# A change to a kernel

A Trainium2 kernel in raw Bass. Each change is traced through the code before it is run; then its result is given, and at the end why.

## The inputs

From the reference program:

~~~python
D_MODEL = 1024
BATCH = 1
SEQ = 256
DEPTH = 4
N_MIXERS = 3
N_FOX_LAYERS = (DEPTH + 2) // 3
N_HGRN_LAYERS = (DEPTH + 1) // 3
N_CONV_LAYERS = DEPTH // 3
FOX_HEADS = 16
FOX_HEAD_DIM = D_MODEL // FOX_HEADS
FOX_BLOCK = 128
FOX_IN_WIDTH = 3 * D_MODEL + FOX_HEADS
FORGET_BIAS_INIT = 1.0
HGRN_EXPAND = 128
HGRN_HEADS = D_MODEL // HGRN_EXPAND
HGRN_KEY_DIM = HGRN_EXPAND
HGRN_VAL_DIM = D_MODEL // HGRN_HEADS
HGRN_KEY_WIDTH = HGRN_HEADS * HGRN_KEY_DIM
HGRN_VAL_WIDTH = HGRN_HEADS * HGRN_VAL_DIM
HGRN_IN_WIDTH = 2 * HGRN_KEY_WIDTH + 2 * HGRN_VAL_WIDTH
HGRN_CHUNK = 64
CONV_WIDTH = 3
N_GROUPS = 4
EXPERTS_PER_GROUP = 8
N_EXPERTS = N_GROUPS * EXPERTS_PER_GROUP
TOP_K = 2
EXPERT_DIM = 256
DEEPNORM_ALPHA = (2 * DEPTH) ** 0.25
DEEPNORM_BETA = (8 * DEPTH) ** -0.25
LN_EPS = 1e-5
RMS_EPS = 1e-6
kernel_name = 'hybrid_fox_hgrn2_shortconv_hmoe_deepnorm'
_drawn_inputs = setup_inputs
def setup_inputs(seed: int = 0) -> dict:
    key = jax.random.key(seed)
    ks = jax.random.split(key, 22)
    d = D_MODEL
    return {
        'x': _normal(ks[0], (BATCH, SEQ, d), 1.0),
        'ln_mix_g': 1.0 + _normal(ks[1], (DEPTH, d), 0.02),
        'ln_mix_b': _normal(ks[2], (DEPTH, d), 0.02),
        'ln_ffn_g': 1.0 + _normal(ks[3], (DEPTH, d), 0.02),
        'ln_ffn_b': _normal(ks[4], (DEPTH, d), 0.02),
        'fox_w_in': _normal(ks[5], (N_FOX_LAYERS, d, FOX_IN_WIDTH), d ** -0.5),
        'fox_b_f': FORGET_BIAS_INIT + _normal(ks[6], (N_FOX_LAYERS, FOX_HEADS), 0.1),
        'fox_w_out': _normal(ks[7], (N_FOX_LAYERS, d, d), d ** -0.5 * DEEPNORM_BETA),
        'hgrn_w_in': _normal(ks[8], (N_HGRN_LAYERS, d, HGRN_IN_WIDTH), d ** -0.5),
        'hgrn_lb_logits': _normal(ks[9], (DEPTH, HGRN_KEY_WIDTH), 0.1),
        'hgrn_norm_g': 1.0 + _normal(ks[10], (N_HGRN_LAYERS, HGRN_VAL_DIM), 0.02),
        'hgrn_w_out': _normal(ks[11], (N_HGRN_LAYERS, HGRN_VAL_WIDTH, d), HGRN_VAL_WIDTH ** -0.5 * DEEPNORM_BETA),
        'conv_w_in': _normal(ks[12], (N_CONV_LAYERS, d, 3 * d), d ** -0.5),
        'conv_w': _normal(ks[13], (N_CONV_LAYERS, CONV_WIDTH, d), CONV_WIDTH ** -0.5),
        'conv_w_out': _normal(ks[14], (N_CONV_LAYERS, d, d), d ** -0.5 * DEEPNORM_BETA),
        'moe_w_group': _normal(ks[15], (DEPTH, d, N_GROUPS), d ** -0.5),
        'moe_b_group': _normal(ks[16], (DEPTH, N_GROUPS), 0.01),
        'moe_w_expert': _normal(ks[17], (DEPTH, d, N_EXPERTS), d ** -0.5),
        'moe_b_expert': _normal(ks[18], (DEPTH, N_EXPERTS), 0.01),
        'moe_w_gate': _normal(ks[19], (DEPTH, N_EXPERTS, d, EXPERT_DIM), d ** -0.5),
        'moe_w_up': _normal(ks[20], (DEPTH, N_EXPERTS, d, EXPERT_DIM), d ** -0.5),
        'moe_w_down': _normal(ks[21], (DEPTH, N_EXPERTS, EXPERT_DIM, d), EXPERT_DIM ** -0.5 * DEEPNORM_BETA),
    }
def setup_inputs(seed=0):
    import zlib
    import numpy as np
    out = dict(_drawn_inputs(seed))
    spreads = {}
    factors = {'fox_b_f': 3.877,
     'hgrn_lb_logits': 6.402,
     'hgrn_norm_g': 7.12,
     'moe_b_group': 8.0,
     'moe_b_expert': 8.0}
    for name, (base, spread) in spreads.items():
        noise = np.random.default_rng([zlib.crc32(name.encode()), seed]).standard_normal(out[name].shape)
        drawn = base * np.exp(spread * noise) if base else spread * noise
        out[name] = __import__('jax').numpy.asarray(drawn.astype(out[name].dtype))
    for name, factor in factors.items():
        out[name] = (out[name] * factor).astype(out[name].dtype)
    return out
~~~

## The kernel

This version passes the check below. Parts that the changes do not touch are left out, as marked.

~~~python
import math
from contextlib import ExitStack
import numpy as np
import concourse.bass as bass
from concourse import mybir
F32 = mybir.dt.float32
I32 = mybir.dt.int32
ACT = mybir.ActivationFunctionType
ALU = mybir.AluOpType
AX = mybir.AxisListType.X
P = 128
D = 1024
KD = D // P
T = 256
TC = T // P
DEPTH = 4
HEADS, HD = 16, 64
HH, HK = 8, 128
CW = 3
NG, EG = 4, 8
NE = NG * EG
ED = 256
FC = ED // P
HB = 512
NH = D // HB
# ... lines 26 to 34 left out
UNIT = 4096
RING = 6
EARLY = 5
SLOTS = RING + EARLY + 1
PARTS = 4
# ... lines 40 to 42 left out
KINDS = [layer % 3 for layer in range(DEPTH)]
# ... lines 44 to 50 left out
def slot_plan():
    at, nth, held = {}, {}, [0] * SLOTS
    order = list(range(RING))
    e0, e1, e2, e3, e4, last = range(RING, SLOTS)
# ... lines 55 to 74 left out
def constants():
# ... lines 76 to 92 left out
    parts["ident"] = np.eye(P)
# ... lines 94 to 96 left out
        n += a.shape[1]
    tables = np.concatenate(spans[:SUMMED] + [i > j] + [sum(masks[:DIRECT + 1])] + masks[DIRECT + 1:], 1).astype(np.float32)
    return np.concatenate([np.asarray(a, np.float32) for a in parts.values()], 1), at, tables
CONST, CONST_AT, TABLES = constants()
MIXER_TABLES = CONST_AT["iota"][0]
SHARED = KD * T + MIXER_TABLES + KD * (NG + NE)
MOE_SCRATCH = UNIT - SHARED
EARLY_AT = 4960
# ... lines 105 to 110 stand in the diff
SEVEN = [("v", 0), ("fg", 1), ("g", 1), ("i", 1), ("v", 3)]
class Fills:
    def __init__(self):
        self.no, self.bank, self.drains = {}, {}, {}
        self.of = {"A": 0, "V": 0}
        self.user, self.before = {}, {}
    def add(self, key, bank, drainers):
        self.no[key] = len(self.no) + 1
        self.bank[key], self.drains[key] = bank, []
        for d in drainers:
            self.of[d] += 1
            self.drains[key].append((d, self.of[d]))
        self.before[key] = self.user.get(bank)
        self.user[bank] = key
    def mark(self, name, banks):
        self.before[name] = [self.user[b] for b in banks if b in self.user]
# ... lines 127 to 130 left out
def plan():
    f = Fills()
    turn = [0]
    def rot(n, base=0):
        turn[0] += 1
        return base + turn[0] % n
    def transposed_x(j):
        for c, half in X_ORDER(j):
            f.add(("xT", j, c, half), rot(4), X_DRAINS(j, c, half))
    def seven(name, l, between=lambda: None):
        banks = {at: rot(8) for at in "xwzv"}
        for p, at, drainer in PRODUCTS:
            if p == 3:
                between()
            f.add((name, l, p), banks[at], drainer)
    transposed_x(-1)
    for l in range(DEPTH):
        kind = KINDS[l]
        if kind == 0:
            for name, drainer in (("q", "A"), ("k", "V")):
                for m in range(4):
                    f.add((name, l, m), rot(8), drainer)
                if name == "q":
# ... lines 154 to 172 stand in the diff
                f.add(("lb", l, h), rot(8), "A")
            for m in range(4):
                f.add(("q", l, m), rot(8), "A")
            for c in range(TC):
                for half in range(2):
                    f.add(("kT", l, c, half), rot(8), "A")
            for name in "gi":
                seven(name, l)
            for h in range(HH):
                for b in range(3):
                    f.add(("E", l, h, b), b, "A")
                if h:
                    f.add(("X", l, h - 1), 3, "A")
                    for c in range(TC):
                        f.add(("sc", l, h - 1, c), 4 + c, "V")
# ... lines 188 to 215 left out
FILLS = plan()
def build(nc, a, out):
    with ExitStack() as ctx:
        def sb(name, shape, dt=F32):
            return ctx.enter_context(nc.sbuf_tensor(name, shape, dt))
        def sem(name):
            return ctx.enter_context(nc.semaphore(name))
# ... lines 223 to 226 left out
        memory = sb("memory", [P, SHARED + EARLY_AT + EARLY * UNIT])
        work = memory[:, SHARED:]
        extra = work[:, O_AT + TC * D:]
# ... lines 230 to 232 left out
        psum = ctx.enter_context(nc.psum_tensor("psum", [P, 8, HB], F32))
# ... lines 234 to 237 left out
        ident, ones, tri, strict = (table(n) for n in ("ident", "ones", "tri", "strict"))
        ln_eps = table("eps")
        alpha_i, causal, iota, rev = (table(n) for n in ("alpha", "causal", "iota", "rev"))
        def region(t, at, shape):
            n = int(np.prod(shape))
            v = t[:, at:at + n]
            if len(shape) == 1:
                return v
            names = "abcd"[:len(shape)]
            spec = f"p ({' '.join(names)}) -> p {' '.join(names)}"
            return v.rearrange(spec, **{k: s for k, s in zip(names[:-1], shape[:-1])})
        xT = region(memory, 0, [KD, T])
        w_router = region(memory, KD * T + MIXER_TABLES, [KD, NG + NE])
        qa = region(work, 0, [HEADS, T])
        ka = region(work, 4096, [HEADS, T])
        v_sb = region(work, 8192, [TC, D])
        o_sb = region(work, O_AT, [TC, D])
        cum = region(work, O_AT, [2, T])
        lf = region(work, O_AT + 512, [TC, HEADS])
        lf_t = region(work, O_AT + 544, [TC, HEADS])
# ... lines 258 to 269 stand in the diff
        oT = region(work, 0, [KD, T])
        affine = region(work, EARLY_AT, [2, D])
        qT = region(work, 0, [HH, T])
        kT = region(work, 2048, [HH, T])
        fg = region(work, 4096, [TC, D])
        i_sb = region(work, 6144, [TC, D])
        sg_sb = region(work, 8192, [TC, D])
        lbs = region(work, O_AT, [2, D])
        lb_diag = region(work, 6144, [KD, P])
        tables = region(work, TABLES_AT, [TABLES.shape[1]])
        spans = tables[:, 0:(SUMMED + 1) * P]
        masks = tables[:, (SUMMED + 1) * P:]
        qk = region(extra, 0, [2, TC, NL, P])
        scT = region(extra, 4096, [2, 3, P])
        square = region(extra, 4864, [TC, P])
# ... lines 285 to 331 left out
        const_in, b_in, w_r_in, wf_in, taps_in, lb_in, cum_in, norm_in = (
            sem(n) for n in ("const_in", "b_in", "w_r_in", "wf_in", "taps_in", "lb_in", "cum_in", "norm_in"))
        x_in = [sem(f"x_in{c}") for c in range(TC)]
        affine_in, last_in, tables_in, spans_in, soon_in = (sem(n) for n in ("affine_in", "last_in", "tables_in", "spans_in", "soon_in"))
        unit_in = [sem(f"unit_in{s}") for s in range(SLOTS)]
        part_in, half_in = [sem(f"part_in{s}") for s in range(1, PARTS)], sem("half_in")
        unit_used, half_ready = sem("unit_used"), sem("half_ready")
        pair_gathered, pair_ready = sem("pair_gathered"), sem("pair_ready")
        bank_filled = sem("bank_filled")
        drained_by = {"A": sem("drained_act"), "V": sem("drained_dve")}
        x_ready, z_ready = [sem(f"x_ready{c}") for c in range(TC)], sem("z_ready")
        nmr_ready, last_ready = sem("nmr_ready"), sem("last_ready")
        var_ready, seed_ready = sem("var_ready"), sem("seed_ready")
        ones_set = sem("ones_set")
# ... lines 346 to 352 stand in the diff
        sg_ready, qd_ready, kd_ready, ssq_ready, on_ready = (
            sem(n) for n in ("sg_ready", "qd_ready", "kd_ready", "ssq_ready", "on_ready"))
        ssqe_ready, rms_seed = sem("ssqe_ready"), sem("rms_seed")
        on_soon, pool_step = sem("on_soon"), sem("pool_step")
        odd_ready, level_picked = sem("odd_ready"), sem("level_picked")
        pad_set, y_conv = sem("pad_set"), sem("y_conv")
        dge_ready, ege_ready, picked_ready, most_ready = (sem(n) for n in ("dge_ready", "ege_ready", "picked_ready", "most_ready"))
        rank_ready = sem("rank_ready")
        MOE = ("sel_ready", "gathered", "xw_ready", "silu_ready", "h_ready", "hT_filled", "hT_ready",
               "y0_ready", "y1_ready", "sel_made")
        first = {n: sem(f"{n}_1") for n in MOE}
        more = {n: sem(f"{n}_n") for n in MOE + ("combined", "shifted")}
        first["unit_used"], more["unit_used"] = unit_used, sem("unit_used_n")
        more_in = [sem(f"more_in{s}") for s in range(RING)]
        out_written = sem("out_written")
        def spare(sems):
            return FREE if sems is more else 0
        def filled(key):
            return bank_filled, FILLS.no[key]
        def drained(key, part=-1):
            engine, count = FILLS.drains[key][part]
            return drained_by[engine], count
        def nmr_count(j, c):
            return 3 * (j // 2) + (c + 1 if j % 2 == 0 else TC + 1)
        def bank(key, n=HB, at=0):
            return psum[:, FILLS.bank[key], at:at + n]
# ... lines 379 to 403 left out
        def _(sp):
            def load(at, *unit):
                if unit == ("mix", 0, 0):
                    for s in range(PARTS):
                        cols = slice(s * UNIT // PARTS, (s + 1) * UNIT // PARTS)
                        sp.dma_start(slot(*unit)[:, cols], a["units"][at][:, cols]).then_inc(
                            part_in[s - 1] if s else unit_in[SLOT_OF[unit]], 16)
                elif unit[0] == "moe" and unit[2] == NQ * QU - 1:
                    for j in range(FC):
                        cols = slice(j * UNIT // FC, (j + 1) * UNIT // FC)
                        sp.dma_start(slot(*unit)[:, cols], a["units"][at][:, cols]).then_inc(
                            half_in if j else unit_in[SLOT_OF[unit]], 16)
                else:
                    sp.dma_start(slot(*unit), a["units"][at]).then_inc(unit_in[SLOT_OF[unit]], 16)
            def mixer(l):
                for m in range(MIX_UNITS[KINDS[l]]):
                    if m >= RING:
                        sp.wait_ge(*mix_used(l, m - RING))
                    elif l:
                        before = [v for v in range(NQ * QU) if SLOT_OF["moe", l - 1, v] == SLOT_OF["mix", l, m]][-1]
                        sp.wait_ge(*moe_used(l - 1, before))
                    load(MIX_AT[l] + m, "mix", l, m)
                    if l and m == RING - 1:
                        sp.wait_ge(*moe_used(l - 1, NQ * QU - 1))
                        sp.dma_start(mixer_tables, a["const"][:, 0:MIXER_TABLES]).then_inc(tables_in, 16)
                        if KINDS[l] == 1:
                            sp.dma_start(tables, a["tables"]).then_inc(spans_in, 16)
            def first_load(l, v):
                s = SLOT_OF["moe", l, v]
                if s == SLOTS - 1:
                    sp.wait_ge(residual_made, l + 1)
                    sp.dma_start(slot("moe", l, v)[:, 0:KD * T], a["units"][MOE_AT[l] + v][:, 0:KD * T]).then_inc(soon_in, 16)
                    sp.wait_ge(*filled(("rank", l)))
# ... lines 437 to 448 stand in the diff
                    sp.wait_ge(*moe_used(l - 1, NQ * QU - 1))
            def experts(l):
                for v in range(NQ * QU):
                    if v < SLOTS:
                        first_load(l, v)
                    else:
                        sp.wait_ge(*moe_used(l, v - SLOTS))
                    if v != SLOTS - 1:
                        load(MOE_AT[l] + v, "moe", l, v)
            def load_quad(l, q, u, to, into):
                sp.dma_start(to, a["units"][bass.ds(q * QU + (MOE_AT[l] + u), 1)].rearrange("n p c -> p (n c)")).then_inc(into, 16)
            def experts_more(l, runs):
                sp.wait_ge(unit_used, NQ * QU * (l + 1))
                with sp.Fori(0, NW - 1) as w:
                    with sp.Fori(0, NQ) as q:
                        sp.wait_ge(more["unit_used"], runs * (MORE * QU) + w * (NQ * QU) + q * QU + FREE)
                        for u in range(QU):
                            load_quad(l, q, u, ring[:, u, :], more_in[u])
            sp.dma_start(const[:], a["const"][:, MIXER_TABLES:]).then_inc(const_in, 16)
            for c in range(TC):
                sp.dma_start(x[:, c, :], a["x"][0, c * P:(c + 1) * P, :]).then_inc(x_in[c], 16)
            runs = 0
            for l in range(DEPTH):
# ... lines 472 to 474 left out
                sp.wait_ge(more["unit_used"], runs * (MORE * QU) + FREE)
# ... lines 476 to 480 left out
        def _(pool):
# ... lines 482 to 495 left out
            def step(ins):
                steps[0] += 1
                ins.then_inc(pool_step, 1)
                pool.wait_ge(pool_step, steps[0])
            def norm_soon(l):
# ... lines 501 to 509 left out
                pool.wait_ge(*drained(("pv", l, SOON - 1)))
                for c in range(TC):
                    o = o_sb[:, c, 0:SOON * HK].rearrange("p (h v) -> p h v", v=HK)
                    nc.gpsimd.tensor_tensor(o, o, rms[:, c, 0:SOON].unsqueeze(2).to_broadcast([P, SOON, HK]), ALU.mult).then_inc(on_soon, 1)
            pool.dma_start(affine_t[:].rearrange("p j g k -> p (j g k)"), a["affine"]).then_inc(affine_in, 16)
            for l in range(DEPTH):
# ... lines 516 to 526 left out
                pool.dma_start(w_router[:, :, 0:NG], a["moe_w_group"][l].rearrange("(k p) c -> p k c", p=P)).then_inc(w_r_in, 16)
                pool.dma_start(w_router[:, :, NG:], a["moe_w_expert"][l].rearrange("(k p) c -> p k c", p=P)).then_inc(w_r_in, 16)
                if l:
                    pool.wait_ge(x_ready[1], 4 * l)
                if kind == 0:
                    nc.gpsimd.memset(qa[64:66, :, :], 1.0).then_inc(ones_set, 1)
                    pool.wait_ge(*drained(("f", l)))
                    nc.gpsimd.memset(ka[64:66, :, :], 1.0).then_inc(ones_set, 1)
                    pool.wait_ge(ones_set, 2 * (j + 1))
# ... lines 536 to 541 stand in the diff
                    for h in range(HH):
                        fours = lambda t: t.rearrange("p c (b r) -> p c b r", r=4)
                        k, f = (t[:, h, :].rearrange("p (c t) -> p c t", c=TC) for t in (kT, fT))
                        e = fours(qk[:, h % 2, :, TWO, :])
                        if h >= 2:
                            pool.wait_ge(*filled(("sc", l, h - 2, TC - 1)))
                        nc.gpsimd.tensor_tensor(e[:, :, :, 0], fours(k)[:, :, :, 0], fours(f)[:, :, :, 1], ALU.mult)
                        nc.gpsimd.tensor_copy(e[:, :, :, 1], fours(k)[:, :, :, 1])
                        pool.wait_ge(*drained(("E", l, h, 2)))
                        for i, m in enumerate(LEVELS[:SUMMED]):
# ... lines 552 to 561 left out
        def _(pe):
# ... lines 563 to 565 left out
            def free(key):
                before = FILLS.before[key]
                for b in before if isinstance(before, list) else [before] if before else []:
                    for part in range(len(FILLS.drains[b])):
                        pe.wait_ge(*drained(b, part))
# ... lines 571 to 573 left out
            def transposes(key, parts):
                free(key)
                for i, t in enumerate(parts):
                    last = nc.tensor.transpose(bank(key, P, i * P), t, ident)
# ... lines 578 to 588 left out
            def weights_unit(l, n, name, m0):
                pe.wait_ge(*landed("mix", l, n))
                w = slot("mix", l, n).rearrange("p (s k c) -> p s k c", s=HB // P, k=KD)
                for m in range(2):
                    key = (name, l, m0 + m)
                    free(key)
                    for s in range(2):
                        if (l, n) == (0, 0) and 2 * m + s:
                            pe.wait_ge(part_in[2 * m + s - 1], 16)
                        for k in range(KD):
# ... lines 599 to 601 left out
                            last = nc.tensor.matmul(bank(key, T, s * T), w[:, 2 * m + s, k, :], xT[:, k, :],
                                                    start=(k == 0), stop=(k == KD - 1))
                    last.then_inc(bank_filled, 1)
            def seven_products(l, n, name, sums, parts, between=None):
# ... lines 606 to 614 left out
                for p, at, _ in PRODUCTS:
# ... lines 616 to 625 left out
                    for k in range(KD // 2):
                        if n == 0 and p in (1, 2):
                            wait_xT(2 * l - 1, 0, (KD // 2) * (p - 1) + k)
                        last = nc.tensor.matmul(bank(key), tokens[:, k, :], weights[:, k, :],
                                                start=(k == 0 and p not in (6, 7, 3)), stop=(k == KD // 2 - 1), skip_group_check=True)
                    last.then_inc(bank_filled, 1)
            def residual(chunks=range(TC)):
                for c in chunks:
                    for k in range(KD):
# ... lines 635 to 641 stand in the diff
                    w = slot("mix", l, n).rearrange("p (k c) -> p k c", k=KD)
                    for part in [range(KD // 2), range(KD // 2, KD)] if between and h == 0 else [range(KD)]:
                        if between and h == 0 and part[0]:
                            between()
                        for c in range(TC):
# ... lines 647 to 652 stand in the diff
                                last.then_inc(z_ready, 1)
                    if h == 0:
                        last.then_inc(half_ready, 1)
            def o_transposes(l, c, half):
                transposes(("oT", l, c, half), [o_sb[:, c, (4 * half + i) * P:(4 * half + i + 1) * P] for i in range(4)])
            def attention(l, j):
                for m in range(2):
                    weights_unit(l, m, "q", 2 * m)
                key = ("f", l)
                free(key)
                pe.wait_ge(wf_in, 32 * (j + 1))
                for c in range(TC):
                    for k in range(KD):
                        last = nc.tensor.matmul(bank(key, HEADS, c * HEADS), xT[:, k, c * P:(c + 1) * P], wf[:, k, :],
                                                start=(k == 0), stop=(k == KD - 1))
                last.then_inc(bank_filled, 1)
# ... lines 669 to 674 left out
                nc.tensor.matmul(psum[0:HEADS, FILLS.bank[key], 0:T], lf[:, 0, :],
                                 mixer_tables[:, CONST_AT["tri"][0]:CONST_AT["ones"][1]], start=True, stop=False)
                nc.tensor.matmul(psum[0:HEADS, FILLS.bank[key], P:T], lf[:, 1, :], tri,
                                 start=False, stop=True).then_inc(bank_filled, 1)
                def scores(h):
                    key = ("S", l, h)
                    free(key)
                    nc.tensor.matmul(bank(key, P), qa[0:66, h, 0:P], ka[0:66, h, 0:P], start=True, stop=True)
                    nc.tensor.matmul(bank(key, T, P), qa[0:66, h, P:T], ka[0:66, h, :],
                                     start=True, stop=True).then_inc(bank_filled, 1)
                def first_scores():
                    pe.wait_ge(*drained(("q", l, 3)))
                    pe.wait_ge(*drained(("k", l, 3)))
                    pe.wait_ge(cum_in, 32 * (j + 1))
# ... lines 689 to 730 stand in the diff
                pe.wait_ge(tables_in, 16 * (l + 1))
                for h in range(NH):
                    free(("lb", l, h))
                    nc.tensor.matmul(bank(("lb", l, h)), ones, lb_diag.rearrange("p m k -> p (m k)")[:, h * HB:(h + 1) * HB],
                                     start=True, stop=True).then_inc(bank_filled, 1)
                for m in range(2):
                    weights_unit(l, 2 + m, "q", 2 * m)
                for c in range(TC):
# ... lines 739 to 744 left out
                pe.wait_ge(*drained(("q", l, 3)))
                pe.wait_ge(log_ready, 4)
                pe.wait_ge(spans_in, 16)
                for h in range(HH + 2):
                    if h < HH:
                        lfh = [fg[:, c, h * P:(h + 1) * P] for c in range(TC)]
                        for c in range(TC):
                            key = ("E", l, h, c)
                            free(key)
                            nc.tensor.matmul(bank(key), lfh[c], spans[:, 0:HB], start=True, stop=True).then_inc(bank_filled, 1)
# ... lines 755 to 759 left out
                    if 1 <= h <= HH:
# ... lines 761 to 767 left out
                        for c in range(TC):
# ... lines 769 to 775 left out
                            for i, m in enumerate(LEVELS[:DIRECT]):
                                for b in range(P // (2 * m)):
                                    at = 2 * m * b
                                    last = nc.tensor.matmul(psum[at:at + m, FILLS.bank[key], at + m:at + 2 * m],
# ... lines 780 to 785 left out
                        for c in range(TC):
                            last = nc.tensor.matmul(bank(key, P, c * P), kT[:, g, c * P:(c + 1) * P],
# ... lines 788 to 827 left out
            def gather_blocks(par, blocks, to, at=0):
                for i, k in enumerate(blocks):
                    for c in range(TC):
                        last = nc.tensor.matmul(psum[:, to, (at + i) * P:(at + i + 1) * P], x[:, c, k * P:(k + 1) * P], sel[:, par, c, :],
# ... lines 832 to 841 left out
            def quad(sems, n, par, slots, ahead, last_quad, first_quad=False):
                pe.wait_ge(sems["h_ready"], n + FREE)
                for u in range(GU):
# ... lines 845 to 853 left out
                    for kk in range(KD // GU):
                        k = u * (KD // GU) + kk
                        for e in range(QE):
                            rows = slice(W * e, W * (e + 1))
                            last = nc.tensor.matmul(psum[rows, 0, :].rearrange("p (t f) -> p t f", t=2),
# ... lines 859 to 870 left out
                for c in range(TC):
                    last = nc.tensor.transpose(psum[:, 3, (FC + c) * P:(FC + c + 1) * P], selg[:, par, c, :], ident)
# ... lines 873 to 877 left out
                def down(h):
# ... lines 879 to 882 left out
                    for j in range(FC):
                        if j and h == NH - 1 and last_quad and sems is first:
                            pe.wait_ge(half_in, 16 * (n // NQ + 1))
                        for e in range(QE):
                            rows = slice(W * e, W * (e + 1))
                            last = nc.tensor.matmul(psum[rows, 2 + h, :], hT[:, j, rows], w[:, e, j],
                                                    start=(j == 0), stop=(j == FC - 1))
                    last.then_inc(sems["unit_used"], 1)
                def combine(h):
                    pe.wait_ge(sems[("y0_ready", "y1_ready")[h]], n + (1 + FREE))
                    for c in range(TC):
                        last = nc.tensor.matmul(psum[:, 4 + NH * c + h, :], hT[:, FC + c, :], y_sb[:, h * HB:(h + 1) * HB],
# ... lines 895 to 900 left out
                if last_quad:
# ... lines 902 to 904 left out
                    last = combine(1)
                else:
                    for h in range(NH):
                        down(h)
                        last = combine(h)
# ... lines 910 to 926 left out
            for l in range(DEPTH):
# ... lines 928 to 935 left out
                for c in range(TC):
# ... lines 937 to 939 left out
                    for k in (0, 1, 4, 5, 2, 3, 6, 7):
                        wait_xT(2 * l, c, k)
                        last = nc.tensor.matmul(bank(("logits", l), NG + NE, c * 64), xT[:, k, c * P:(c + 1) * P],
# ... lines 943 to 945 left out
                    last = residual([c])
# ... lines 947 to 966 left out
        def _(act):
            steps = [0]
            def step(ins):
                steps[0] += 1
                ins.then_inc(act_step, 1)
                act.wait_ge(act_step, steps[0])
            def drain(key, dst, src, func=ACT.Copy, **kw):
                act.wait_ge(*filled(key))
                nc.scalar.activation(dst, src, func, **kw).then_inc(drained_by["A"], 1)
# ... lines 976 to 990 left out
            def o_drains(l, parts):
                for c, half in parts:
                    key = ("oT", l, c, half)
                    drain(key, oT[:, 4 * half:4 * half + 4, c * P:(c + 1) * P], bank(key).rearrange("p (k t) -> p k t", k=4))
# ... lines 995 to 1027 left out
            def attention(l, j):
                act.wait_ge(lfz_ready, j + 1)
                step(nc.scalar.activation(lf_t, lf_z, ACT.Abs))
                step(nc.scalar.activation(lf_t, lf_t, ACT.Exp, scale=-1.0))
                nc.scalar.preload_act_table_set("natural_log")
                nc.scalar.activation(lf_t, lf_t, ACT.Ln, bias=1.0).then_inc(lfe_ready, 1)
                nc.scalar.preload_act_table_set("natural_log_exp_and_others")
                for m in range(4):
                    key = ("q", l, m)
                    act.wait_ge(*filled(key))
                    for s in range(2):
                        ins = nc.scalar.activation(qa[0:HD, 4 * m + s:4 * m + s + 3:2, :],
                                                   psum[HD * s:HD * (s + 1), FILLS.bank[key], :].rearrange("p (m t) -> p m t", m=2),
                                                   ACT.Copy, scale=-HD ** -0.5)
                    ins.then_inc(drained_by["A"], 1)
                if l == 0:
# ... lines 1044 to 1064 stand in the diff
                nc.scalar.preload_act_table_set("natural_log")
                for h in range(NH):
                    key, cols = ("lb", l, h), slice(h * HB, (h + 1) * HB)
                    act.wait_ge(*filled(key))
                    nc.scalar.activation(lbs[:, 1, cols], bank(key), ACT.Copy, scale=-1.0, bias=1.0)
                    nc.scalar.activation(lbs[:, 0, cols], bank(key), ACT.Copy).then_inc(drained_by["A"], 1)
                for m in range(4):
                    drain(("q", l, m), qT[:, 2 * m:2 * m + 2, :], bank(("q", l, m)).rearrange("p (m t) -> p m t", m=2))
                for c in range(TC):
                    for half in range(2):
                        key = ("kT", l, c, half)
                        act.wait_ge(*filled(key))
                        heads, tokens = slice(4 * half, 4 * half + 4), slice(c * P, (c + 1) * P)
                        gates = bank(key).rearrange("p (k t) -> p k t", k=4)
                        nc.scalar.activation(fT[:, heads, tokens], gates, ACT.Copy)
                        nc.scalar.activation(kT[:, heads, tokens], gates, ACT.Copy, scale=-1.0, bias=1.0).then_inc(drained_by["A"], 1)
# ... lines 1081 to 1087 left out
                for h in range(HH + 2):
# ... lines 1089 to 1098 left out
                    if h >= 2:
# ... lines 1100 to 1102 left out
                        for c in range(TC):
                            ins = nc.scalar.activation(square[:, c, :], bank(("pv", l, g), P, c * P), ACT.Square,
                                                       accum_out=ssq[:, c, g:g + 1])
# ... lines 1106 to 1175 left out
        def _(dve):
            v = nc.vector
            steps = [0]
            def step(ins):
                steps[0] += 1
                ins.then_inc(dve_step, 1)
                dve.wait_ge(dve_step, steps[0])
# ... lines 1183 to 1200 left out
            def o_drains(l):
                key = ("oT", l, 1, 1)
                dve.wait_ge(*filled(key))
                v.tensor_copy(oT[:, 4:8, P:T], bank(key).rearrange("p (k t) -> p k t", k=4)).then_inc(drained_by["V"], 1)
# ... lines 1205 to 1209 left out
            def norm(j):
# ... lines 1211 to 1232 left out
                if j == 2 * DEPTH - 1:
                    dve.wait_ge(last_in, 32)
                    for c in range(TC):
                        statistics(c)
                        for h in range(NH):
                            ins = v.scalar_tensor_tensor(out=x[:, c, h * HB:(h + 1) * HB], in0=z[c][h], scalar=mv[:, c, 0:1],
# ... lines 1239 to 1283 left out
            def weight_sums(l, n, name, parts, numbers):
                b11, b21, b12, b22 = blocks(l, n)
                count = 4 * SEVEN.index((name, l))
                for i in numbers:
                    if i == 1:
                        dve.wait_ge(*landed("mix", l, n))
                        dve.wait_ge(*landed("mix", l, n + 1))
                        ins = v.tensor_tensor(parts[:, 0], b12, b11, ALU.subtract)
                    elif i == 2:
                        dve.wait_ge(parts_ready, count + 1)
                        ins = v.tensor_tensor(parts[:, 1], b22, parts[:, 0], ALU.subtract)
                    elif i == 3:
                        ins = v.tensor_tensor(b12, b22, b12, ALU.subtract)
                    else:
                        dve.wait_ge(parts_ready, count + 2)
                        dve.wait_ge(*filled((name, l, 2)))
                        ins = v.tensor_tensor(b21, b21, parts[:, 1], ALU.subtract)
# ... lines 1301 to 1311 left out
                    v.tensor_tensor(at(h, c), at(h, c), bank(key), ALU.add).then_inc(drained_by["V"], 1)
            def attention(l, j):
# ... lines 1314 to 1316 left out
                dve.wait_ge(*filled(key))
                v.tensor_tensor(lf_z, bank(key, TC * HEADS).rearrange("p (c h) -> p c h", c=TC),
                                bf.unsqueeze(1).to_broadcast([P, TC, HEADS]), ALU.add).then_inc(drained_by["V"], 1)
                dve.wait_ge(*drained(key))
# ... lines 1321 to 1325 left out
                for m in range(4):
                    key = ("k", l, m)
                    dve.wait_ge(*filled(key))
                    for s in range(2):
                        ins = v.tensor_copy(ka[0:HD, 4 * m + s:4 * m + s + 3:2, :],
                                            psum[HD * s:HD * (s + 1), FILLS.bank[key], :].rearrange("p (m t) -> p m t", m=2))
                    ins.then_inc(drained_by["V"], 1)
                key = ("cum", l)
                dve.wait_ge(*filled(key))
                c16 = psum[0:HEADS, FILLS.bank[key], 0:T]
                v.tensor_copy(cum[0:HEADS, 0, :], c16)
                v.tensor_scalar(cum[0:HEADS, 1, :], c16, -1.0, None, ALU.mult).then_inc(drained_by["V"], 1)
                if l == 0:
                    lower_bounds()
# ... lines 1340 to 1369 stand in the diff
                step(v.tensor_reduce(lb_m, lb_in_sb.rearrange("p r k -> p k r"), AX, ALU.max))
                v.tensor_tensor(lb_e, lb_in_sb, lb_m.unsqueeze(1).to_broadcast([P, DEPTH, KD]),
                                ALU.subtract).then_inc(lbx_ready, 1)
                dve.wait_ge(lbe_ready, 1)
                step(v.tensor_reduce(lb_s, lb_e.rearrange("p r k -> p k r"), AX, ALU.add))
                step(v.reciprocal(lb_s, lb_s))
                step(v.tensor_reduce(lb_m, lb_e[:, 1:l + 1, :].rearrange("p r k -> p k r"), AX, ALU.add))
                step(v.tensor_tensor(lb_v, lb_m, lb_s, ALU.mult))
            def hgrn(l):
# ... lines 1379 to 1387 left out
                for i, (h, c) in enumerate(JOINED):
                    f, cols = fg[:, c, h * HB:(h + 1) * HB], slice(h * HB, (h + 1) * HB)
                    dve.wait_ge(gate_ready, i + 1)
                    dve.wait_ge(*drained(("lb", l, h)))
                    step(v.tensor_tensor(f, f, lbs[:, 1, cols], ALU.mult))
                    v.tensor_tensor(f, f, lbs[:, 0, cols], ALU.add).then_inc(fg_ready, 1)
# ... lines 1394 to 1408 left out
                for h in range(HH + 2):
# ... lines 1410 to 1426 left out
                    if 1 <= h <= HH:
                        g = h - 1
                        to = scT[:, g % 2, 0:TC, :]
# ... lines 1430 to 1444 left out
                    if h >= 2:
# ... lines 1446 to 1449 left out
                        cols = slice(g * HK, (g + 1) * HK)
# ... lines 1451 to 1463 left out
            def convolution(l):
                dve.wait_ge(taps_in, 16 * CW)
                dve.wait_ge(pad_set, 1)
                for m in range(4):
# ... lines 1468 to 1475 left out
                    for w in range(CW):
                        for k in (2 * m, 2 * m + 1):
# ... lines 1478 to 1480 left out
                            else:
                                ins = v.scalar_tensor_tensor(out=yT[:, k, :], in0=z, scalar=tap, in1=yT[:, k, :],
# ... lines 1483 to 1485 left out
            def first_best(*searches):
                for part in range(5):
                    for of, n, largest, at, ranks, onehot in searches:
                        if part == 0:
                            ins = v.tensor_reduce(largest, of, AX, ALU.max)
                        elif part == 1:
                            ins = v.tensor_tensor(ranks, of, over(largest, n), ALU.is_equal)
                        elif part == 2:
                            back = rev[:, 0:n].unsqueeze(1).unsqueeze(1).to_broadcast([P, TC, of.shape[2], n])
                            ins = v.tensor_tensor(ranks, ranks, back, ALU.mult)
                        elif part == 3:
                            ins = v.tensor_reduce(at, ranks, AX, ALU.max)
                        else:
                            ins = v.tensor_tensor(onehot, ranks, over(at, n), ALU.is_equal)
# ... lines 1500 to 1526 left out
                v.tensor_reduce(cmax, bank(key, NE, 2 * NE), AX, ALU.max).then_inc(drained_by["V"], 1)
# ... lines 1528 to 1641 left out
~~~

## The check

Each version is built for the chip and then run in the instruction-level simulator with its race detector on. The run must end, and the outputs must be finite and agree with the reference within bounds. A version can fail by a data race, a semaphore race, a deadlock, NaN or inf, wrong values, a read of memory that it has not written, or a refusal by the build. The simulator fills memory that was never written with NaN and refuses most reads of bytes that still belong to an earlier tile.

## Change 1, to the kernel above

~~~diff
--- before.py
+++ after.py
@@ -105,6 +105,7 @@
 O_AT = 10240
 TABLES_AT = EARLY_AT + EARLY * UNIT - TABLES.shape[1]
 AHEAD = 3
+LAG, HELD = 4, 5
 SOON = 6
 PRODUCTS = ((1, "x", "A"), (2, "w", "V"), (6, "x", "A"), (5, "z", "A"), (4, "v", "V"), (7, "x", "A"), (3, "z", "V"))
 JOINED = [(0, 0), (1, 1), (0, 1), (1, 0)]
@@ -154,19 +155,14 @@
                     f.add(("f", l), rot(8), "V")
             f.add(("cum", l), rot(8), "V")
             seven("v", l, lambda: [f.add(("S", l, g), rot(8), "V") for g in range(AHEAD)])
-            for h in range(2, HEADS + 3):
+            for h in range(AHEAD, HEADS + LAG + 1):
                 banks = 8 if h < HEADS - 2 else 4
-                if AHEAD <= h < HEADS:
+                if h < HEADS:
                     f.add(("S", l, h), rot(banks), "V")
-                if h == HEADS + 1:
-                    for c in range(TC):
-                        f.add(("oT", l, c, 0), rot(4), "A")
-                if 2 <= h < HEADS + 2:
-                    f.add(("PT", l, h - 2), rot(banks), "A")
-                if h >= 3:
-                    f.add(("O", l, h - 3), rot(banks), "V")
-            for c in range(TC):
-                f.add(("oT", l, c, 1), rot(4), "AV"[c])
+                if LAG <= h < HEADS + LAG:
+                    f.add(("PT", l, h - LAG), rot(banks), "AV"[h % 2])
+                if h >= LAG + 2 and h % 2 == 0:
+                    f.add(("O", l, (h - LAG) // 2 - 1), rot(banks), "V")
         elif kind == 1:
             seven("fg", l)
             for h in range(NH):
@@ -258,12 +254,12 @@
         lf_z = region(work, O_AT + 576, [TC, HEADS])
         wf = region(work, EARLY_AT - KD * HEADS, [KD, HEADS])
         bf = region(small, 176, [HEADS])
-        sm = region(extra, 0, [3, 384])
-        pT = region(extra, 1152, [2, 384])
-        psums = region(extra, 1920, [HEADS, TC])
-        nmax = region(extra, 1952, [3, TC])
-        rsum = region(extra, 1958, [2, TC])
-        fox_sums = region(extra, 2100, [4, KD // 2, P])
+        fox_sums = region(work, O_AT + 608, [4, KD // 2, P])
+        sm = region(extra, 608, [HELD, 384])
+        pT = region(extra, 608 + HELD * 384, [4, 384])
+        psums = region(extra, 608 + (HELD + 4) * 384, [HEADS, TC])
+        nmax = region(extra, 640 + (HELD + 4) * 384, [HELD, TC])
+        rsum = region(extra, 656 + (HELD + 4) * 384, [4, TC])
         fox_parts = region(work, EARLY_AT + (EARLY - 2) * UNIT, [2, KD // 2, HB])
         hgrn_sums = region(extra, 7168, [4, KD // 2, P])
         hgrn_parts = region(extra, 0, [2, KD // 2, HB])
@@ -346,7 +342,7 @@
         residual_made = sem("residual_made")
         dve_step, act_step = sem("dve_step"), sem("act_step")
         lfz_ready, lfe_ready, lf_ready = sem("lfz_ready"), sem("lfe_ready"), sem("lf_ready")
-        nmax_ready, p_ready = sem("nmax_ready"), sem("p_ready")
+        p_ready, rsum_ready, p_normal = sem("p_ready"), sem("rsum_ready"), sem("p_normal")
         sums_ready, parts_ready, gate_ready = sem("sums_ready"), sem("parts_ready"), sem("gate_ready")
         fg_ready, log_ready = sem("fg_ready"), sem("log_ready")
         lbx_ready, lbe_ready, diag_ready = sem("lbx_ready"), sem("lbe_ready"), sem("diag_ready")
@@ -437,12 +433,12 @@
                     sp.dma_start(slot("moe", l, v)[:, KD * T:], a["units"][MOE_AT[l] + v][:, KD * T:]).then_inc(unit_in[s], 16)
                 elif s < RING:
                     sp.wait_ge(*mix_used(l, [m for m in range(MIX_UNITS[KINDS[l]]) if SLOT_OF["mix", l, m] == s][-1]))
-                elif KINDS[l] == 1 or (KINDS[l] == 0 and s == RING + 1):
+                elif KINDS[l] == 1:
                     sp.wait_ge(*filled(("oT", l, TC - 1, 1)))
                 elif KINDS[l] == 0 and s == RING + EARLY - 2:
                     sp.wait_ge(*filled(("v", l, 7)))
-                elif KINDS[l] == 0 and s in (RING, RING + 2):
-                    sp.wait_ge(*(filled if s == RING else drained)(("O", l, HEADS - 1)))
+                elif KINDS[l] == 0 and s <= RING + 2:
+                    sp.wait_ge(*filled(("O", l, HEADS // 2 - 1)))
                 elif KINDS[l] == 2 and s == RING:
                     sp.wait_ge(z_ready, TC * (2 * l + 1))
                 elif l:
@@ -536,6 +532,12 @@
                     pool.wait_ge(*drained(("cum", l)))
                     pool.dma_start(qa[65:66, :, :], cum[0:HEADS, 1:2, :]).then_inc(cum_in, 16)
                     pool.dma_start(ka[64:65, :, :], cum[0:HEADS, 0:1, :]).then_inc(cum_in, 16)
+                    for h in range(HEADS):
+                        pool.wait_ge(rsum_ready, j * HEADS + h + 1)
+                        for c, cols in enumerate((slice(0, P), slice(P, 3 * P))):
+                            e = sm[:, h % HELD, cols]
+                            ins = nc.gpsimd.tensor_tensor(e, e, rsum[:, h % 4, c:c + 1].to_broadcast([P, cols.stop - cols.start]), ALU.mult)
+                        ins.then_inc(p_normal, 1)
                 elif kind == 1:
                     pool.wait_ge(log_ready, 4)
                     pool.wait_ge(*filled(("i", l, 7)))
@@ -635,7 +637,7 @@
                         last = nc.tensor.matmul(psum[:, 4 + NH * c + k // 4, k % 4 * P:(k % 4 + 1) * P], xT[:, k, c * P:(c + 1) * P], alpha_i,
                                                 start=(k % 4 == 0), stop=False, skip_group_check=True)
                 return last
-            def output_projection(l, lhs, between=None):
+            def output_projection(l, lhs, between=None, pairs=False):
                 for h in range(NH):
                     n = IN_UNITS[KINDS[l]] + h
                     pe.wait_ge(*landed("mix", l, n))
@@ -647,6 +649,8 @@
                             for k in part:
                                 if (h, c) == (NH - 1, TC - 1) and k >= KD - 3 and k < KD - 1:
                                     x_transposes(2 * l, 0, k - (KD - 3))
+                                if pairs and (h, c) == (0, 0):
+                                    pe.wait_ge(*drained(("O", l, k)))
                                 last = nc.tensor.matmul(psum[:, 4 + NH * c + h, :], lhs[:, k, c * P:(c + 1) * P], w[:, k, :],
                                                         start=False, stop=(k == KD - 1), skip_group_check=True)
                             if h == NH - 1:
@@ -689,42 +693,38 @@
                     for h in range(AHEAD):
                         scores(h)
                 seven_products(l, 4, "v", fox_sums, fox_parts, first_scores)
-                for h in range(2, HEADS + 3):
-                    if AHEAD <= h < HEADS:
+                for h in range(AHEAD, HEADS + LAG + 1):
+                    if h < HEADS:
                         scores(h)
-                    if h == HEADS + 1:
-                        pe.wait_ge(*drained(("O", l, HEADS // 2 - 1)))
-                        for c in range(TC):
-                            o_transposes(l, c, 0)
-                    if 2 <= h < HEADS + 2:
-                        g = h - 2
+                    if LAG <= h < HEADS + LAG:
+                        g = h - LAG
                         key = ("PT", l, g)
                         free(key)
-                        pe.wait_ge(p_ready, j * HEADS + g + 1)
+                        pe.wait_ge(p_normal, j * HEADS + g + 1)
                         for i in range(3):
-                            last = nc.tensor.transpose(bank(key, P, i * P), sm[:, g % 3, i * P:(i + 1) * P], ident)
+                            last = nc.tensor.transpose(bank(key, P, i * P), sm[:, g % HELD, i * P:(i + 1) * P], ident)
                         last.then_inc(bank_filled, 1)
-                    if h >= 3:
-                        g = h - 3
-                        key = ("O", l, g)
+                    if h >= LAG + 2 and h % 2 == 0:
+                        pair = (h - LAG) // 2 - 1
+                        key = ("O", l, pair)
                         free(key)
-                        if g == 0:
+                        if pair == 0:
                             pe.wait_ge(*drained(("v", l, 3)))
-                        pe.wait_ge(*drained(("PT", l, g)))
-                        pair = slice((g // 2) * P, (g // 2 + 1) * P)
-                        nc.tensor.matmul(bank(key, P), pT[:, g % 2, 0:P], v_sb[:, 0, pair], start=True, stop=True)
-                        nc.tensor.matmul(bank(key, P, P), pT[:, g % 2, P:T], v_sb[:, 0, pair], start=True, stop=False)
-                        nc.tensor.matmul(bank(key, P, P), pT[:, g % 2, T:3 * P], v_sb[:, 1, pair],
-                                         start=False, stop=True).then_inc(bank_filled, 1)
-                free(("z banks", l))
-                residual([0])
-                pe.wait_ge(*drained(("O", l, HEADS - 1)))
-                for c in range(TC):
-                    o_transposes(l, c, 1)
-                residual([1])
-                pe.wait_ge(*drained(("oT", l, 0, 1)))
-                pe.wait_ge(*drained(("oT", l, 1, 1)))
-                output_projection(l, oT)
+                        for g in (2 * pair, 2 * pair + 1):
+                            pe.wait_ge(*drained(("PT", l, g)))
+                        for keys in range(TC):
+                            for s in range(2):
+                                g = 2 * pair + s
+                                to = psum[s * HD:(s + 1) * HD, FILLS.bank[key], keys * P:T]
+                                last = nc.tensor.matmul(to, v_sb[:, keys, g * HD:(g + 1) * HD], pT[:, g % 4, keys * T:keys * P + T],
+                                                        start=(keys == 0), stop=(keys == TC - 1), skip_group_check=True)
+                        last.then_inc(bank_filled, 1)
+                    if h == HEADS + 1:
+                        free(("z banks", l))
+                        residual([0])
+                    if h == HEADS + 3:
+                        residual([1])
+                output_projection(l, oT, pairs=True)
             def hgrn(l):
                 seven_products(l, 0, "fg", hgrn_sums, hgrn_parts)
                 pe.wait_ge(diag_ready, 1)
@@ -1044,21 +1044,24 @@
                     act.wait_ge(lbx_ready, 1)
                     nc.scalar.activation(lb_e, lb_e, ACT.Exp).then_inc(lbe_ready, 1)
                 def weigh(h):
-                    act.wait_ge(nmax_ready, j * HEADS + h + 1)
+                    act.wait_ge(*drained(("S", l, h)))
                     for c in range(TC):
                         cols = slice(0, P) if c == 0 else slice(P, 3 * P)
-                        e = sm[:, h % 3, cols]
+                        e = sm[:, h % HELD, cols]
                         ins = nc.scalar.activation(e, e, ACT.Exp, scale=-1.0,
-                                                   bias=nmax[:, h % 3, c:c + 1], accum_out=psums[:, h, c:c + 1])
+                                                   bias=nmax[:, h % HELD, c:c + 1], accum_out=psums[:, h, c:c + 1])
                     ins.then_inc(p_ready, 1)
                 seven_drains("v", l, v_sb)
                 for g in range(AHEAD):
                     weigh(g)
-                for h in range(2, HEADS + 2):
-                    drain(("PT", l, h - 2), pT[:, h % 2, :], bank(("PT", l, h - 2), 3 * P))
-                    if AHEAD <= h < HEADS:
+                for h in range(AHEAD, HEADS + LAG):
+                    if h >= LAG and h % 2 == 0:
+                        g = h - LAG
+                        if g >= 4:
+                            act.wait_ge(*filled(("O", l, g // 2 - 2)))
+                        drain(("PT", l, g), pT[:, g % 4, :], bank(("PT", l, g), 3 * P))
+                    if h < HEADS:
                         weigh(h)
-                o_drains(l, [(0, 0), (1, 0), (0, 1)])
             def hgrn(l):
                 seven_drains("fg", l, fg)
                 gate_blocks("fg", l, fg, ACT.Sigmoid)
@@ -1340,30 +1343,34 @@
                 joined("v", l, v_sb, [2])
                 weight_sums(l, 4, "v", fox_parts, (4,))
                 joined("v", l, v_sb, [4])
-                for h in range(HEADS + 3):
+                for h in range(HEADS + LAG + 2):
                     if h == AHEAD:
                         joined("v", l, v_sb, [3])
+                    if h > LAG and h % 2 == 0:
+                        g = h - LAG - 1
+                        key = ("PT", l, g)
+                        dve.wait_ge(*filled(key))
+                        if g >= 4:
+                            dve.wait_ge(*filled(("O", l, g // 2 - 2)))
+                        v.tensor_copy(pT[:, g % 4, :], bank(key, 3 * P)).then_inc(drained_by["V"], 1)
+                    if h >= LAG + 3 and h % 2:
+                        pair = (h - LAG - 1) // 2 - 1
+                        key = ("O", l, pair)
+                        dve.wait_ge(*filled(key))
+                        v.tensor_copy(oT[:, pair, :], bank(key, T)).then_inc(drained_by["V"], 1)
                     if h < HEADS:
                         key = ("S", l, h)
                         dve.wait_ge(*filled(key))
-                        if h >= 3:
-                            dve.wait_ge(*filled(("PT", l, h - 3)))
-                        s = sm[:, h % 3, :]
-                        v.tensor_tensor_reduce(s[:, 0:P], causal[:, 0:P], bank(key, P), 1.0, 3e38, ALU.add, ALU.min, nmax[:, h % 3, 0:1])
-                        v.tensor_tensor_reduce(s[:, P:3 * P], causal[:, P:3 * P], bank(key, T, P), 1.0, 3e38, ALU.add, ALU.min,
-                                               nmax[:, h % 3, 1:2]).then_inc(drained_by["V"], 1)
-                        v.engine_nop().then_inc(nmax_ready, 1)
-                    if h >= 3:
-                        g = h - 3
-                        key = ("O", l, g)
+                        if h >= HELD:
+                            dve.wait_ge(*filled(("PT", l, h - HELD)))
+                        for c, cols in enumerate((slice(0, P), slice(P, 3 * P))):
+                            ins = v.tensor_tensor_reduce(sm[:, h % HELD, cols], causal[:, cols], bank(key)[:, cols], 1.0, 3e38,
+                                                         ALU.add, ALU.min, nmax[:, h % HELD, c:c + 1])
+                        ins.then_inc(drained_by["V"], 1)
+                    if 2 <= h < HEADS + 2:
+                        g = h - 2
                         dve.wait_ge(p_ready, j * HEADS + g + 1)
-                        step(v.reciprocal(rsum[:, g % 2, :], psums[:, g, :]))
-                        dve.wait_ge(*filled(key))
-                        for c in range(TC):
-                            ins = v.tensor_scalar(o_sb[:, c, g * HD:(g + 1) * HD], bank(key, HD, c * P + (g % 2) * HD),
-                                                  rsum[:, g % 2, c:c + 1], None, ALU.mult)
-                        ins.then_inc(drained_by["V"], 1)
-                o_drains(l)
+                        v.reciprocal(rsum[:, g % 4, :], psums[:, g, :]).then_inc(rsum_ready, 1)
             def lower_bounds():
                 l = KINDS.index(1)
                 dve.wait_ge(lb_in, 16)
~~~

### Trace

1. Hunks in order.
- `LAG, HELD = 4, 5` are new constants.
- `plan()`: the attention fills become S, PT (drainer alternating A, V) and eight paired O fills; the fox "oT" fills go.
- Regions: `fox_sums` moves to O_AT+608. `sm` gets 5 slots, `pT` 4, `nmax` 5 and `rsum` 4.
- Semaphores: `nmax_ready` goes; `rsum_ready` and `p_normal` come.
- SP: early slots RING..RING+2 wait on the last O fill.
- Pool: 16 in-place multiplies of `sm` by `rsum`.
- `output_projection` gets `pairs`.
- PE: new loop, with O written transposed.
- ACT: `weigh` waits on the drain of S; only even PT are drained there.
- DVE: odd PT drains, O copies into `oT`, reciprocals.

2. Drain numbers: does the order planned for "V" equal the order that DVE executes?
- Plan after v4: S0 S1 S2 v3 S3 S4 S5 PT1 S6 O0 S7 PT3 S8 O1 ... S14 O4 S15 PT11 O5 PT13 O6 PT15 O7. (h=5 adds S5, then PT1 with "AV"[1]; h=6 adds S6, PT2 on A, O0.)
- DVE: h=0..2 give S0..S2; h=3 gives joined 3, S3; then S4, S5; h=6 gives PT1 (g=6-5), S6; h=7 gives O0 ((7-5)//2-1=0), S7; h=8 gives PT3, S8; h=15 gives O4, S15; h=16 PT11; 17 O5; 18 PT13; 19 O6; 20 PT15; 21 O7.
- The two lists are equal, and `range(HEADS + LAG + 2)` ends at 21.
- ACT drains PT0, PT2 .. PT14 at h=4..18, which is the plan's A order. Every `drained` count names the right increment.

3. PE fill order against the plan.
- PE at h: S h, PT h-4, then O (h-4)//2-1 for even h≥6, up to h=20 giving O7. The plan uses the same expressions and range, so `bank_filled` numbers agree.

4. Regions in columns of `work`; `extra` starts at 10240+2048=12288.
- `lf_z` ends at 10848. `fox_sums` holds 4·4·128=2048, so it spans 10848..12896.
- `sm` is 12896..14816, `pT` 14816..16352, `psums` 16352..16384, `nmax` 16384..16394, `rsum` 16400..16408.
- `fox_parts` starts at 4960+3·4096=17248. Nothing overlaps, and the old `o_sb` is no longer used by fox. The places of the lower-bound buffers are left out, so nothing is claimed about them.

5. Does `oT`, at work 0..2048, destroy live `qa`?
- `oT[:, pair, :]` covers exactly the 256 columns of `qa` head `pair`, 0..7.
- DVE copies after `filled(("O", l, pair))`. PE issued S of head `pair` earlier (pair ≤ 2·pair+1), and the Trainium skill, on the tensor engine, states that matmuls complete in program order. The overwrite is ordered after the read.

6. The `sm` chain for head g.
- DVE writes and increments V; ACT waits `drained(("S", l, h))`, exponentiates and increments `p_ready`; DVE waits it, takes the reciprocal and increments `rsum_ready`; Pool waits j·16+g+1, multiplies and increments `p_normal`; PE waits it and transposes.
- Reuse: S h waits for filled PT h-5, so S5 waits PT0, and slot 0 has been read. Every earlier user precedes that transpose.
- `nmax` is the accumulator output of the same `tensor_tensor_reduce` whose completion now signals. The old nop carried a second semaphore. ACT already signals its `accum_out` on the activation itself. Here the increment sits on the second `tensor_tensor_reduce` itself.
- Only the second Pool multiply increments. The skill's GPSIMD page warns that consecutive Pool instructions do not synchronise cores with each other. Here, however, each core runs its own FIFO, and the instruction completes when all eight are done. Both multiplies are elementwise on native partitions with a `[P, 1]` factor, so `p_normal` covers both.

7. `rsum` has 4 slots: can reciprocal g+4 overwrite a slot that Pool still reads?
- Reciprocal 4 comes at h=6, after S6 waited for filled PT1, which needs `p_normal` 2. Head 0 was finished.
- At the tail, reciprocal 14 (h=16) follows PT11's fill, which covers head 10. Reciprocal 15 (h=17) needs head 11, already covered by that same fill.

8. `pT` has 4 slots.
- Both drainers wait `filled(("O", l, g // 2 - 2))` for g≥4. For g=4 that is O0, readers of slots 0 and 1; for g=11 it is O3, heads 6 and 7, and 11%4=3=7%4. O(pair) waits for both PT drains, one on A and one on V. This use is ordered in both directions.

9. O arithmetic.
- PT columns 0:128 are keys 0 × queries 0, 128:256 keys 0 × queries 1, 256:384 keys 1 × queries 1.
- For keys=0 the moving slice is 0:256 and the output 0:256. For keys=1 it is 256:384 into 128:256. Shapes match, and the missing block is the causal zero.
- Output partitions 0:64 and 64:128 are separate quadrant pairs, so the second `start` leaves the first group's written bits alone. The keys=1 matmuls then accumulate per half.
- Row s·64+d of `oT[:, pair]` is feature pair·128+s·64+d, which the projection contracts as block k=pair. Normalising before the product gives the same value as dividing afterwards.

10. Deadlock: banks and engine orders.
- Five fills per two heads over eight banks. Numbering from S6=0: S10 is 10 and takes O0's bank (DVE h=7); O2 is 12 and takes PT3's (DVE h=8). Both drains precede the need.
- From h=14 four banks carry S14 PT10 O4 S15 PT11 PT12 O5 PT13 PT14 O6 PT15 O7. PT11 needs S14, PT12 needs PT10, PT13 needs S15, O6 needs PT12, PT15 needs O5, O7 needs PT13.
- DVE reaches O5 at h=17 after PT11, with no wait on PT15. PT15 needs reciprocal 15, also at h=17. The tail drains.
- Start: reciprocal 0 at h=2 now precedes joined 3. It needs ACT past products 1, 6, 5 and 7 and exp 0. PE fills S0..S2 after 7 without waiting for 3. `seven_drains` is partly left out; by PRODUCTS product 3 belongs to V, so no printed line makes ACT wait for it.

11. Residual moved to h=17 and 19.
- Banks 4..7 are not assigned from h=14 on, and `free(("z banks", l))` waits for their last users, S13 or earlier fills. DVE and ACT pass those by themselves.
- In the projection `(h, c) == (0, 0)` waits on each O drain k=0..7 before reading `oT[:, k]`; later chunks follow on the same queue.

12. SP reloads.
- Slots RING..RING+2 cover columns 4960..17248: part of `ka`, `v_sb`, `cum`, `lf`, `lf_t`, `lf_z`, `fox_sums`, `sm`, `pT`, `psums`, `nmax`, `rsum`.
- O7 is the last PE reader of `v_sb` and `pT`, and every PT fill, Pool multiply and reciprocal precedes it through steps 6 and 8. `oT` ends at 2048, outside these slots. `fox_parts` keeps its wait on product 7.

13. Weighing. No fault emerges from the printed lines. The riskiest new access is Pool's in-place multiply in the rotating `sm` and `rsum`, closed by `pe.wait_ge(p_normal, j * HEADS + g + 1)` together with `filled(("PT", l, h - HELD))`. What remains uncertain is the unprinted buffers and `seven_drains`. The forecast is a pass.

Verdict before the run: it passes the check (chance of passing: 84 in 100).

### Result

The version passed the check. It also gave the right result on a Trainium2 chip.

## Why change 1 passed

A near version failed with a data race:

~~~text
RaceCondition: Single-core race (core 0)
READ(memory) without proper synchronization with prior op WRITE(memory) which is DVE instruction #67, but this READ is only synchronized with DVE instructions through #65.
Prior Instruction I-8371 : DVE TensorCopy wait:S[bank_filled]>=29 out=[dt.float32@memory_set+18432:[[28672, 128], [1, 384]]] in=[dt.float32@psum_set+1024:[[4096, 128], [1, 384]]]  update:S[drained_dve]++1
[cut]
~~~

From that version to this one:

~~~diff
--- before.py
+++ after.py
@@ -1347,4 +1347,16 @@
                     if h == AHEAD:
                         joined("v", l, v_sb, [3])
+                    if h > LAG and h % 2 == 0:
+                        g = h - LAG - 1
+                        key = ("PT", l, g)
+                        dve.wait_ge(*filled(key))
+                        if g >= 4:
+                            dve.wait_ge(*filled(("O", l, g // 2 - 2)))
+                        v.tensor_copy(pT[:, g % 4, :], bank(key, 3 * P)).then_inc(drained_by["V"], 1)
+                    if h >= LAG + 3 and h % 2:
+                        pair = (h - LAG - 1) // 2 - 1
+                        key = ("O", l, pair)
+                        dve.wait_ge(*filled(key))
+                        v.tensor_copy(oT[:, pair, :], bank(key, T)).then_inc(drained_by["V"], 1)
                     if h < HEADS:
                         key = ("S", l, h)
@@ -1360,16 +1372,4 @@
                         dve.wait_ge(p_ready, j * HEADS + g + 1)
                         v.reciprocal(rsum[:, g % 4, :], psums[:, g, :]).then_inc(rsum_ready, 1)
-                    if h > LAG and h % 2 == 0:
-                        g = h - LAG - 1
-                        key = ("PT", l, g)
-                        dve.wait_ge(*filled(key))
-                        if g >= 4:
-                            dve.wait_ge(*filled(("O", l, g // 2 - 2)))
-                        v.tensor_copy(pT[:, g % 4, :], bank(key, 3 * P)).then_inc(drained_by["V"], 1)
-                    if h >= LAG + 3 and h % 2:
-                        pair = (h - LAG - 1) // 2 - 1
-                        key = ("O", l, pair)
-                        dve.wait_ge(*filled(key))
-                        v.tensor_copy(oT[:, pair, :], bank(key, T)).then_inc(drained_by["V"], 1)
             def lower_bounds():
                 l = KINDS.index(1)
~~~

Every `drained(key)` is a position planned in advance. `f.add` gives the fill the next count of its drainer, but all DVE drains increment one semaphore, `drained_dve`. The count therefore names the right drain only if DVE executes its drains in `plan()` order. That rule comes from the code.

`plan()` adds S at h, then PT h-4, then O. On "V" this gives S5, PT1, S6, O0, S7, PT3. DVE serves PT and O one trip later, so both must stand before that trip's S. The passing version does this: trip 6 runs `v.tensor_copy(pT[:, g % 4, :], bank(key, 3 * P))` for PT1, then S6; trip 7 runs O0, then S7.

The near version had both blocks after S and the reciprocal, so S6's increment supplied the count planned for PT1. `pe.wait_ge(*drained(("PT", l, g)))` could then pass before the copy. In the message the copy waits `bank_filled` 29 and reads psum offset 1024, which is bank 2; both fit PT1 of layer 0. A read ordered only through #65 while the copy is #67 fits S6's second reduce, the reciprocal and the copy. The reader's name is cut; it is likely an O0 matmul.

The trace in hindsight. The forecast was right. Step 2 decided it: it lists the "V" order of plan and of DVE, and both recount as equal through O7. That is exactly what the near version broke. Step 13 ranked Pool's multiply as riskiest instead.

Two details are false. Step 1 counts 16 Pool multiplies; the diff issues two per head, 32 in a layer, as step 6 assumes, and nothing rests on the count. Step 11 says that the last users of banks 4..7 are "S13 or earlier fills". PT9 is filled at h=13 after S13 and also takes `rot(8)`. Counting on from PT1 in bank 2 of layer 0, S13 is in bank 5 and PT9 in bank 6. DVE drains PT9 at h=14, so the conclusion stands.

The pass settles, for the simulator and this chip run, the doubts about lower-bound buffers (step 4) and `seven_drains` (step 10), which rested on left-out lines.

To carry over. When drains on one engine share a counting semaphore whose values come from a planned order, and a change moves a drain to a later loop trip, list that engine's increments over two trips and compare them with the plan, including which block comes first inside the trip.
